# A change to a kernel

A Trainium2 kernel in raw Bass. Each change is traced through the code before it is run; then its result is given, and at the end why.

## The inputs

From the reference program:

~~~python
D_MODEL = 1024
BATCH = 1
SEQ = 256
DEPTH = 2
PLE_DIM = 256
N_EVEN = (DEPTH + 1) // 2
N_ODD = DEPTH // 2
D_FF = 2816
NORM_EPS = 1e-6
LN_EPS = 1e-5
GM_CHUNK = 128
GM_HEADS = 8
GM_HEAD_DIM = 128
GM_WIDTH = GM_HEADS * GM_HEAD_DIM
SSD_HEAD_DIM = 64
SSD_HEADS = 16
SSD_INNER = SSD_HEADS * SSD_HEAD_DIM
SSD_GROUPS = 2
SSD_STATE = 128
SSD_CONV = 4
SSD_CHUNK = 128
SSD_CONV_CH = SSD_INNER + 2 * SSD_GROUPS * SSD_STATE
HYB_IN = 2 * GM_WIDTH + SSD_INNER + SSD_CONV_CH + SSD_HEADS
HYB_OUT = GM_WIDTH + SSD_INNER
MLA_HEADS = 16
MLA_NOPE = 128
MLA_ROPE = 64
MLA_V = 128
MLA_Q_LORA = 256
MLA_KV_LORA = 128
MLA_QK = MLA_NOPE + MLA_ROPE
MLA_IN = MLA_Q_LORA + MLA_KV_LORA + MLA_ROPE
ROPE_BASE = 10000.0
ATTN_BLOCK = 128
kernel_name = "hybrid_gmlp_ssd_mla_macaron"
~~~

The reference program's inputs, by name, type and shape:

~~~text
x: float32 [1, 256, 1024]
p: float32 [2, 1, 256, 256]
positions: int32 [1, 256]
ffn1_pre_g: float32 [2, 1024]
ffn1_w_in: float32 [2, 1024, 5632]
ffn1_w_down: float32 [2, 2816, 1024]
ffn1_post_g: float32 [2, 1024]
mix_pre_g: float32 [2, 1024]
mix_post_g: float32 [2, 1024]
ffn2_pre_g: float32 [2, 1024]
ffn2_w_in: float32 [2, 1024, 5632]
ffn2_w_down: float32 [2, 2816, 1024]
ffn2_post_g: float32 [2, 1024]
ple_pre_g: float32 [2, 1024]
ple_w_gate: float32 [2, 1024, 1024]
ple_w_proj: float32 [2, 256, 1024]
ple_post_g: float32 [2, 1024]
hyb_w_in: float32 [1, 1024, 4624]
gm_ln_g: float32 [1, 1024]
gm_ln_b: float32 [1, 1024]
gm_w_s: float32 [1, 8, 128, 128]
gm_b_s: float32 [1, 8, 128]
ssd_conv_w: float32 [1, 4, 1536]
ssd_conv_b: float32 [1, 1536]
ssd_dt_bias: float32 [1, 16]
ssd_a_log: float32 [1, 16]
ssd_d: float32 [1, 16]
ssd_norm_g: float32 [1, 1024]
hyb_w_out: float32 [1, 2048, 1024]
mla_w_in: float32 [1, 1024, 448]
mla_q_norm_g: float32 [1, 256]
mla_kv_norm_g: float32 [1, 128]
mla_w_uq: float32 [1, 256, 3072]
mla_w_ukv: float32 [1, 128, 4096]
mla_w_out: float32 [1, 2048, 1024]
~~~

## The kernel

This version passes the check below. Parts that the changes do not touch are left out, as marked.

~~~python
from contextlib import ExitStack
import numpy as np
import concourse.bass as bass
from concourse import mybir
D = 1024
SEQ = 256
P = 128
D_FF = 2816
PLE = 256
BANK = 512
UNIT = 2048
RING = 3
KT = D // P
# ... lines 14 to 27 left out
STAGES = [("ffn", 0), ("hyb", 0), ("ffn", 1), ("ple", 0), ("ffn", 2), ("mla", 0), ("ffn", 3), ("ple", 1)]
N_UNITS = {"ffn": FFN_UNITS, "hyb": 26, "ple": 5, "mla": 15}
def hybrid_trunk(nc, stages, a, out):
# ... lines 31 to 35 left out
    for s, (kind, _) in enumerate(stages):
        first[s] = n_units
        n_units += N_UNITS[kind]
    NS = len(stages)
    ctx = ExitStack()
    with ctx:
        base = 16512
        at = [base]
        def place(name, shape, dt=f32, offset=None):
            size = int(np.prod(shape[1:])) * (2 if dt == bf16 else 4)
            if offset is None:
                offset = at[0]
                at[0] += (size + 31) // 32 * 32
            return nc.alloc_sbuf_tensor_at(name, shape, dt, offset=offset)
        raw = place("raw", [P, RING, UNIT])
        WH = place("WH", [P, RING, UNIT], f32r)
        WL = place("WL", [P, RING, UNIT], f32r)
        x_at = at[0]
        XH = place("XH", [P, KT, SEQ], f32r)
        XL = place("XL", [P, KT, SEQ], f32r)
        c_at = at[0]
        CH = place("CH", [P, 16, SEQ], f32r)
# ... lines 58 to 64 stand in the diff
        ident = place("ident", [P, P])
        zeros = place("zeros", [P, BANK], bf16)
        stat = place("stat", [P, 128])
        nhalf = place("nhalf", [P, 8])
        tri = place("tri", [P, P])
        cmask = place("cmask", [P, 2 * P])
        cosT = place("cosT", [P, 2, ROPE // 2])
        sinT = place("sinT", [P, 2, ROPE // 2])
        mark = place("mark", [P, 8])
# ... lines 74 to 81 left out
        gsb = place("gsb", [P, 2, D], offset=s_at + 8192)
        p_raw = place("p_raw", [P, 2, SEQ], offset=c_at + 8192)
        p_hi = place("p_hi", [P, 2, SEQ], f32r, offset=c_at + 8192 + 2048)
        p_lo = place("p_lo", [P, 2, SEQ], f32r, offset=c_at + 8192 + 4096)
        PS = ctx.enter_context(nc.psum_tensor("PS", [P, 8, BANK], f32))
        A, B, C, T = 0, 1, 2, 3
        def acc(t):
            return PS[:, 4 + 2 * t:6 + 2 * t, :]
        sems = {}
        def sem(name):
# ... lines 92 to 99 stand in the diff
        chains = {"dve_chain": 0, "pool_chain": 0}
        def link(eng, name, ins):
            chains[name] += 1
            ins.then_inc(sem(name), 1)
            eng.wait_ge(sem(name), chains[name])
        def unit_at(n, k, step):
            return n if k is None else k * step + n
        def load_unit(sp, n, k=None, step=0):
            if n >= RING:
                sp.wait_ge(sem("w_hi"), unit_at(n - RING + 1, k, step))
                sp.wait_ge(sem("w_lo"), unit_at(n - RING + 1, k, step))
            if k is None:
                src = a["stream"][n, :, :]
            else:
                src = a["stream"][bass.ds(k * step + n, 1), :, :].rearrange("a p n -> (a p) n")
            sp.dma_start(raw[:, n % RING, :], src).then_inc(sem(f"raw{n % RING}"), 16)
        def split_hi(act, n, k=None, step=0):
# ... lines 117 to 120 left out
            if n >= RING:
                act.wait_ge(sem("w_used"), unit_at(n - RING + 1, k, step))
            act.activation(WH[:, n % RING, :], raw[:, n % RING, :], ACT.Copy).then_inc(sem("w_hi"), 1)
        def split_lo(dve, n, k=None, step=0):
            if n >= n_units:
                return
            dve.wait_ge(sem("w_hi"), unit_at(n + 1, k, step))
            dve.tensor_tensor(WL[:, n % RING, :], raw[:, n % RING, :], WH[:, n % RING, :],
                              ALU.subtract).then_inc(sem("w_lo"), 1)
        def split_lo_half(eng, n, part):
            eng.wait_ge(sem("w_hi"), n + 1)
            cols = slice(part * UNIT // 2, (part + 1) * UNIT // 2)
            return eng.tensor_tensor(WL[:, n % RING, cols], raw[:, n % RING, cols], WH[:, n % RING, cols], ALU.subtract)
# ... lines 134 to 146 left out
        def tok(t):
            return slice(t * P, (t + 1) * P)
        by_pool = {first[s] + 1: s for s in range(1, NS)}
        def split_done(pe, n, k=None, step=0):
            if k is None and n in by_pool:
                pe.wait_ge(sem("w_lo_pool"), 2 * by_pool[n])
                pe.wait_ge(sem("w_lo_half"), by_pool[n])
            else:
                pe.wait_ge(sem("w_lo"), unit_at(n + 1, k, step))
# ... lines 156 to 161 left out
        def wide(pe, n, t, bank, xh, xl, kt, start, stop, done=None, k=None, step=0, middle=None):
            split_done(pe, n, k, step)
            wh = whole(WH, n).rearrange("p (k n) -> p k n", k=2)
            wl = whole(WL, n).rearrange("p (k n) -> p k n", k=2)
            for c in range(2):
                if c and middle is not None:
                    middle()
                for q in range(2):
                    ins = product(pe, PS[:, bank + c, :], xh[:, kt + q, tok(t)], xl[:, kt + q, tok(t)],
                                  wh[:, q, c * BANK:(c + 1) * BANK], wl[:, q, c * BANK:(c + 1) * BANK],
                                  start and q == 0, stop and q == 1)
                if (t, c) == (1, 1):
                    ins.then_inc(sem("w_used"), 1)
                elif done:
                    ins.then_inc(sem(done), 1)
        def col(s, t, what):
            c = (2 * s + t) * 8 + what
            return stat[:, c:c + 1]
        SQ, RS = 0, 1
        POST_RS, POST_SQ = 2, 3
        def post_factor(s):
            return 0.5 if stages[s][0] == "ffn" else 1.0
        def half(a_):
            return slice(a_ * BANK, (a_ + 1) * BANK)
# ... lines 186 to 192 stand in the diff
        def post_square(act, s, t):
            for b in range(2):
                if stages[s][0] == "ple":
                    ple_sigmoid(act, s, t, b)
            for b in range(2):
                src, ready, value = source(s, t, b)
                act.wait_ge(ready, value)
                act.activation(junk[:, t, half(b)], src, ACT.Square, scale=1.0 / 32 / post_factor(s),
                               accum_out=col(s, t, POST_SQ + b)).then_inc(sem("post_sq"), 1)
        def h_ready(eng, s, t, b=1):
            if s:
                eng.wait_ge(sem("h_new"), 4 * (s - 1) + 2 * t + b + 1)
            else:
                eng.wait_ge(sem(f"x_loaded{t}"), 16)
        def pre_square(act, s, t):
            h_ready(act, s, t)
            act.activation(junk[:, t, :], h[:, t, :], ACT.Square, scale=1.0 / 32, accum_out=col(s, t, SQ))\
               .then_inc(sem("pre_sq"), 1)
        def inverse_rms(pool, s, t):
            pool.wait_ge(sem("pre_sq"), 2 * s + t + 1)
            link(pool, "pool_chain", pool.tensor_scalar(col(s, t, RS), col(s, t, SQ), 1.0, EPS, ALU.mult, ALU.add))
            pool.tensor_tensor(col(s, t, RS), col(s, t, RS), nhalf[:, 0:1], ALU.pow).then_inc(sem("pre_rs"), 1)
        def gained(dve, s, t, b):
            src, ready, value = source(s, t, b)
            dve.wait_ge(ready, value)
# ... lines 218 to 224 stand in the diff
                                                        EPS / post_factor(s) ** 2, ALU.add, ALU.add))
            pool.tensor_tensor(col(s, t, POST_RS), col(s, t, POST_RS), nhalf[:, 0:1], ALU.pow)\
# ... lines 227 to 264 stand in the diff
            if s + 1 < NS:
# ... lines 266 to 284 stand in the diff
            m = first[s] if s < NS else n_units
            if s:
                post_square(act, s - 1, 0)
            if s == NS:
                post_square(act, s - 1, 1)
# ... lines 290 to 295 stand in the diff
                post_square(act, s - 1, 1)
            pre_square(act, s, 0)
            split_to(m + 3 if stages[s][0] == "ple" else m + 2)
            if stages[s][0] == "mla":
                return
            x_high(act, s, 1)
            pre_square(act, s, 1)
            if stages[s][0] == "ffn":
                if s == 0:
                    act.wait_ge(sem("consts"), 1)
# ... lines 306 to 327 stand in the diff
        def boundary_pool(pool, s):
            if s:
                post_inverse_rms(pool, s - 1, 0)
                if s < NS:
                    for n in (first[s], first[s] + 1):
                        split_lo_half(pool, n, 0).then_inc(sem("w_lo_pool"), 1)
                post_inverse_rms(pool, s - 1, 1)
            if s == NS:
                return
            for t in range(1 if stages[s][0] == "mla" else 2):
                inverse_rms(pool, s, t)
        def load_gains(pool, s):
# ... lines 340 to 348 stand in the diff
                return v if k is None else k * 2 + v
            def n1(d=0):
                v = 6 * f + c + 1 - d
                return v if k is None else k + v
            start = c == 0 and k is None
            width = CHUNK // 2 if half else CHUNK
            units = 1 if half else 2
            per = KT // units
            pairs = [(j, t) for j in range(2 * units) for t in range(2)]
            for j, t in lagged(range(4)) if start else pairs:
                up, part = j // units, j % units
# ... lines 360 to 365 left out
                if start and not up:
                    x_there(pe, s, t, part)
                if up and part == 0 and t == 0 and not start:
                    pe.wait_ge(sem("h_lo"), n1(1))
                if up and part == 0 and t == 1:
                    pe.wait_ge(sem("silu"), n2(0))
                bank = (C, A)[t] if up else (A, B)[t]
                for q in range(per):
                    if start and (j, t, q) == (1, 0, per - 1):
                        transpose_x(pe, s, 1, (0,))
                    kt = part * per + q
                    ins = product(pe, PS[:, bank, 0:width], XH[:, kt, tok(t)], XL[:, kt, tok(t)],
                                  wh[:, q, :], wl[:, q, :], kt == 0, kt == KT - 1)
                if t == 1:
                    ins.then_inc(sem("w_used"), 1)
                elif part == units - 1:
                    ins.then_inc(sem("up" if up else "gate"), 1)
            return n2, n1
        def ffn_down_pe(pe, g, j, t, k=None):
            wide(pe, g + j, t, 4 + 2 * t, HH, HL, 2 * j, False, False, None, k, 6)
        def ffn_transpose_pe(pe, n2, kts=4):
            for t in range(2):
                pe.wait_ge(sem("acted"), n2(t))
# ... lines 389 to 392 left out
            ins.then_inc(sem("h_tr"), 1)
        def ffn_pe(pe, s):
            f, u = stages[s][1], first[s]
# ... lines 396 to 406 left out
            n2, n1 = ffn_chunk_pe(pe, f, s, g, FULL, half=True)
# ... lines 408 to 411 left out
            pe.wait_ge(sem("h_lo"), n1())
            wide(pe, g + 4, 0, 4, TH, TL, 0, False, True, "out_done")
            ffn_down_pe(pe, g + 2, 1, 1)
            wide(pe, g + 4, 1, 6, TH, TL, 0, False, True, "out_done", middle=next_x(pe, s))
        def ffn_product_done(eng, name, f, c, t, n, k):
            if t == 0:
                eng.wait_ge(sem(name), unit_at(6 * f + c + 1, k, 1))
            else:
                eng.wait_ge(sem("w_used"), unit_at(n + 1, k, 6))
        def ffn_silu(act, s, f, c, n, k=None, width=CHUNK):
            for t in range(2):
                v = 12 * f + 2 * c + t + 1
                ffn_product_done(act, "gate", f, c, t, n, k)
                if c == 0:
                    act.wait_ge(sem("pre_rs"), 2 * s + t + 1)
                if v > 2:
                    act.wait_ge(sem("acted"), v - 2 if k is None else k * 2 + (v - 2))
                act.activation(sg[:, t, 0:width], PS[:, (A, B)[t], 0:width], ACT.Silu, scale=col(s, t, RS))\
                   .then_inc(sem("silu"), 1)
# ... lines 431 to 434 left out
        def ffn_high(act, f, c, k=None, kts=4, high=HH):
            v = 6 * f + c + 1
            act.wait_ge(sem("h_tr"), v if k is None else k + v)
            act.activation(h_tile(high, kts), h_bank(kts), ACT.Copy).then_inc(sem("h_hi"), 1)
        def ffn_low(dve, f, c, k=None, kts=4, high=HH, low=HL):
            v = 6 * f + c + 1
            dve.wait_ge(sem("h_hi"), v if k is None else k + v)
            dve.tensor_tensor(h_tile(low, kts), h_bank(kts), h_tile(high, kts), ALU.subtract)\
               .then_inc(sem("h_lo"), 1)
        def ffn_mult(dve, s, f, c, n, k=None, width=CHUNK):
            for t in range(2):
                ffn_product_done(dve, "up", f, c, t, n, k)
                if c == 0:
                    dve.wait_ge(sem("silu"), 12 * f + t + 1)
                if t == 0 and 6 * f + c > 0:
                    w = 6 * f + c
                    dve.wait_ge(sem("h_tr"), w if k is None else k + w)
                dve.scalar_tensor_tensor(act_h[:, t, 0:width], PS[:, (C, A)[t], 0:width], col(s, t, RS),
                                         sg[:, t, 0:width], ALU.mult, ALU.mult).then_inc(sem("acted"), 1)
        def ffn_act(act, s, done, split_to):
            f, u = stages[s][1], first[s]
# ... lines 456 to 474 left out
            if s + 1 < NS and stages[s + 1][0] == "ple":
                act.wait_ge(sem("p_loaded"), 16 * (stages[s + 1][1] + 1))
                act.activation(p_hi[:, :, :], p_raw[:, :, :], ACT.Copy).then_inc(sem("p_hi"), 1)
            ffn_high(act, f, FULL, kts=2, high=TH)
            split_to(g + 5)
        def ffn_dve(dve, s, done, split_to):
            f, u = stages[s][1], first[s]
# ... lines 482 to 500 left out
            if s + 1 < NS and stages[s + 1][0] == "ple":
                dve.wait_ge(sem("p_hi"), stages[s + 1][1] + 1)
                dve.tensor_tensor(p_lo[:, :, :], p_raw[:, :, :], p_hi[:, :, :], ALU.subtract)\
                   .then_inc(sem("p_lo"), 1)
            ffn_low(dve, f, FULL, kts=2, high=TH, low=TL)
        def ffn_pool(pool, s):
            if s + 1 < NS and stages[s + 1][0] == "hyb":
                hyb_early(pool)
            if s + 1 < NS and stages[s + 1][0] == "mla":
                h_ready(pool, s, 1)
                mla_early(pool)
            if s + 1 < NS and stages[s + 1][0] == "ple":
                h_ready(pool, s, 1)
                pool.dma_start(p_raw[:, :, :], a["p_t"][stages[s + 1][1]].rearrange("(k p) n -> p k n", p=P))\
                    .then_inc(sem("p_loaded"), 16)
# ... lines 516 to 526 stand in the diff
                     middle=(lambda: transpose_x(pe, s, 1)) if (j, t) == (0, 0) else None)
        def ple_sigmoid(act, s, t, b):
            i, n = stages[s][1], 2 * t + b
            if n < 3:
                act.wait_ge(sem("ple_gate"), 3 * i + n + 1)
            else:
                act.wait_ge(sem("w_used"), first[s] + 5)
            act.wait_ge(sem("pre_rs"), 2 * s + t + 1)
            act.activation(gsb[:, t, half(b)], PS[:, n, :], ACT.Sigmoid, scale=col(s, t, RS)).then_inc(sem("ple_sig"), 1)
# ... lines 536 to 542 stand in the diff
            load_table(act, ACT.Sigmoid)
        def ple_dve(dve, s, done, split_to):
            split_to(first[s] + 4)
        for name in ("p_loaded", "p_hi", "p_lo", "ple_gate", "ple_sig"):
            sem(name)
        XBC, Z, V, UU = (0, 1, 2), (3, 4), (5, 6), (7, 8)
# ... lines 549 to 568 left out
        vt = hn
        gm_g = place("gm_g", [P, GM_W], offset=c_at)
        gm_b = place("gm_b", [P, GM_W], offset=c_at + 4096)
        dt_w = place("dt_w", [P, KT, HEADS], offset=c_at + 16384)
        dt_hi = place("dt_hi", [P, KT, HEADS], f32r, offset=c_at + 16384 + 512)
        dt_lo = place("dt_lo", [P, KT, HEADS], f32r, offset=c_at + 16384 + 1024)
# ... lines 575 to 585 left out
        CW, CB, BS = smc(0, 48), smc(48, 12), smc(60, 8)
# ... lines 587 to 604 left out
        def per_head(ap, n, width):
            return ap.unsqueeze(2).broadcast_to([P, n, width])
# ... lines 607 to 612 left out
        def hyb_pe(pe, s):
            u = first[s]
            def gemm(idx, parts=(0, 1)):
# ... lines 616 to 618 left out
                for j, t in order:
# ... lines 620 to 627 left out
                    for q in range(4):
                        if (idx, j, t, q) == (0, 1, 0, 3):
                            transpose_x(pe, s, 1, (0,))
                        kt = 4 * j + q
                        ins = product(pe, PS[:, PAIR[idx] + t, :], XH[:, kt, tok(t)], XL[:, kt, tok(t)],
                                      wh[:, q, :], wl[:, q, :], kt == 0, kt == KT - 1)
                    if t == 1:
                        ins.then_inc(sem("w_used"), 1)
# ... lines 636 to 654 left out
            def cumulated(t, g):
# ... lines 656 to 663 left out
                for r in range(GH):
                    c = t * HEADS + g * GH + r
                    ins = pe.matmul(PS[:, CT + r // 4, (r % 4) * P:(r % 4 + 1) * P],
                                    DA[:, c:c + 1].broadcast_to([P, P]), tri[:, :], start=True, stop=True)
# ... lines 668 to 692 left out
            def transpose_out(src, t, done):
                for q in range(8):
                    ins = pe.transpose(PS[:, CT + q // 4, (q % 4) * P:(q % 4 + 1) * P],
                                       src[:, t, q * P:(q + 1) * P], ident[:, :])
                ins.then_inc(sem(done), 1)
            def out_unit(j, t):
# ... lines 699 to 703 left out
                wide(pe, u + 18 + j, t, 4 + 2 * t, CH, CL, 2 * j, j == 0, j == 7, "out_done" if j == 7 else None,
# ... lines 705 to 714 left out
            for kt in range(KT):
                ins = product(pe, PS[0:HEADS, P1, 0:SEQ], dt_hi[:, kt, :], dt_lo[:, kt, :], XH[:, kt, :], XL[:, kt, :],
                              kt == 0, kt == KT - 1)
# ... lines 718 to 720 left out
            for t in range(2):
                ins = pe.transpose(PS[:, P1, t * HEADS:(t + 1) * HEADS], dtT[:, tok(t)], ident[0:HEADS, 0:HEADS])
# ... lines 723 to 728 left out
            pe.matmul(PS[:, C, 32:48], tri[:, P - 1:P].broadcast_to([P, P]), DA[:, 0:HEADS], start=True, stop=True)\
# ... lines 730 to 791 left out
        def hyb_act(act, s, done, split_to):
            u = first[s]
            def evacuate(idx):
                act.wait_ge(sem("w_used"), u + 2 * idx + 2)
                if idx in XBC:
                    if idx:
                        act.wait_ge(sem("hy_trx"), idx)
                    dst, f = xt[:, :, :], ACT.Copy
# ... lines 800 to 807 left out
                if idx == 0:
                    act.wait_ge(sem("pre_rs"), 2 * s + 2)
                for t in range(2):
                    ins = act.activation(dst[:, t, :], PS[:, PAIR[idx] + t, :], f, scale=col(s, t, RS))
                ins.then_inc(sem("hy_ev"), 1)
            def first_tap(j):
# ... lines 814 to 818 left out
                for q in range(4):
                    c = 4 * j + q
                    ins = act.activation(ca[:, q, :], cx[:, c, 0:SEQ], ACT.Identity, bias=CB[:, c:c + 1],
                                         scale=CW[:, 4 * c:4 * c + 1])
# ... lines 823 to 829 left out
            def copy_xs(t):
                act.wait_ge(sem("hy_back"), t + 1)
                act.activation(xs[:, t, :], flat_pair(CT), ACT.Copy).then_inc(sem("hy_xs"), 1)
            def out_high(t, base, tr, hi):
                act.wait_ge(sem(tr), t + 1)
                act.activation(CH[:, base:base + 8, tok(t)],
                               pair(CT).rearrange("p a (k n) -> p (a k) n", n=P), ACT.Copy).then_inc(sem(hi), 1)
            split_to(u + 2)
            act.wait_ge(sem("hy_dtw"), 16)
            act.activation(dt_hi[:, :, :], dt_w[:, :, :], ACT.Copy).then_inc(sem("hy_dth"), 1)
# ... lines 840 to 877 left out
            act.activation(Btok[:, :], PS[:, C, 0:2 * P], ACT.Copy).then_inc(sem("hy_bt"), 1)
# ... lines 879 to 896 left out
            act.activation(stT[:, :, :], pair(CT), ACT.Copy).then_inc(sem("hy_stv"), 1)
# ... lines 898 to 902 left out
        def hyb_dve(dve, s, done, split_to):
# ... lines 904 to 924 left out
            def segment(t, g):
# ... lines 926 to 932 left out
                chain(dve.tensor_tensor(Eg[:, g, :, :], flat_pair(CT).rearrange("p (h l) -> p h l", h=GH),
                                        per_head(ACS[:, c:c + GH], GH, P), ALU.subtract))
                dve.tensor_scalar(Eg[:, g, :, :], Eg[:, g, :, :], 0.0, None, ALU.min).then_inc(sem("hy_seg"), 1)
            def weigh(t, g):
                n = 2 * t + g
                dve.wait_ge(sem("hy_exp"), n + 1)
                dve.tensor_tensor(Eg[:, g, :, :], Eg[:, g, :, :],
                                  cbm[:, n, :].unsqueeze(1).broadcast_to([P, GH, P]), ALU.mult)\
# ... lines 941 to 953 left out
            def normalise(c):
                dve.wait_ge(sem("hy_mv"), c + 1)
                dve.wait_ge(sem("hy_rv"), c + 1)
                for r in range(8):
                    v = vt[:, c, r * P:(r + 1) * P]
                    ins = dve.tensor_scalar(v, v, MV[:, 2 * r:2 * r + 1], RV[:, r:r + 1], ALU.subtract, ALU.mult)
# ... lines 960 to 970 left out
            def out_low(t, base, hi, lo):
                dve.wait_ge(sem(hi), t + 1)
                dve.tensor_tensor(CL[:, base:base + 8, tok(t)], pair(CT).rearrange("p a (k n) -> p (a k) n", n=P),
                                  CH[:, base:base + 8, tok(t)], ALU.subtract).then_inc(sem(lo), 1)
# ... lines 975 to 986 left out
            dve.tensor_tensor(dt_lo[:, :, :], dt_w[:, :, :], dt_hi[:, :, :], ALU.subtract).then_inc(sem("hy_dtl"), 1)
# ... lines 988 to 1003 left out
            dve.wait_ge(sem("pre_rs"), 2 * s + 2)
# ... lines 1005 to 1031 left out
            dve.tensor_tensor(DTE, ACS[:, 32:48], ACS[:, 0:HEADS], ALU.subtract).then_inc(sem("hy_dea"), 1)
# ... lines 1033 to 1045 left out
            dve.tensor_tensor(cbm[:, :, :], PS[:, T, :].rearrange("p (n l) -> p n l", l=P),
                              tri[:, :].unsqueeze(1).broadcast_to([P, 4, P]), ALU.mult).then_inc(sem("hy_cbm"), 1)
# ... lines 1048 to 1089 left out
        def hyb_early(pool):
            pool.dma_start(dt_w[:, :, :], a["dt_w"]).then_inc(sem("hy_dtw"), 16)
            pool.dma_start(sm[:, 0:68], a["hy_cols"]).then_inc(sem("hy_small"), 16)
            pool.dma_start(sm[:, 68:116], a["hy_rows"].partition_broadcast(P)).then_inc(sem("hy_small"), 16)
# ... lines 1094 to 1097 left out
        def hyb_pool(pool, s):
# ... lines 1099 to 1101 left out
            pool.dma_start(gm_g[:, :], a["gm_g"].partition_broadcast(P)).then_inc(sem("hy_gm"), 16)
            pool.dma_start(gm_b[:, :], a["gm_b"].partition_broadcast(P)).then_inc(sem("hy_gm"), 16)
# ... lines 1104 to 1119 left out
            pool.wait_ge(sem("w_used"), first[s] + 18)
            pool.dma_start(ng[:, :], a["ssd_g"].partition_broadcast(P)).then_inc(sem("hy_ng"), 16)
# ... lines 1122 to 1146 left out
        LSQ, LRS = msm[:, 0:4], msm[:, 4:8]
# ... lines 1148 to 1163 left out
        def piece_emptied(pe, n):
            for m in range(n - 1, -1, -1):
                if PIECES[m][0] == PIECES[n][0]:
                    who = PIECES[m][1]
                    pe.wait_ge(sem(DONE[who]), sum(PIECES[i][1] == who for i in range(m + 1)))
                    return
        def piece_ready(eng, s, n):
            if PIECES[n][2] is None:
                eng.wait_ge(sem("ml_X"), sum(PIECES[i][2] is None for i in range(n + 1)))
            else:
                eng.wait_ge(sem("w_used"), first[s] + PIECES[n][2] + 1)
        def piece_filled(ins, n):
            ins.then_inc(sem("ml_X" if PIECES[n][2] is None else "w_used"), 1)
        def mla_pe(pe, s):
# ... lines 1178 to 1183 left out
            for j, t in lagged(range(2)):
# ... lines 1185 to 1190 left out
                for q in range(4):
# ... lines 1192 to 1195 left out
                    kt = 4 * j + q
                    ins = product(pe, PS[:, 2 * t, 0:448], XH[:, kt, tok(t)], XL[:, kt, tok(t)],
                                  wh[:, q, 0:448], wl[:, q, 0:448], kt == 0, kt == KT - 1)
                if t == 1:
                    ins.then_inc(sem("w_used"), 1)
                elif j == 1:
                    ins.then_inc(sem("ml_in"), 1)
            def rope_queries(t):
# ... lines 1204 to 1208 left out
                for c in range(2):
                    for q in range(2):
                        ins = product(pe, PS[:, PIECES[n][0][c], :], cTH[:, q, tok(t)], cTL[:, q, tok(t)],
# ... lines 1212 to 1214 left out
            def values(t, part):
# ... lines 1216 to 1218 left out
                for c in range(2):
                    cols = slice((2 * part + c) * BANK, (2 * part + c + 1) * BANK)
                    ins = product(pe, PS[:, PIECES[n][0][c], :], cTH[:, 2, tok(t)], cTL[:, 2, tok(t)],
# ... lines 1222 to 1258 left out
            def scores(hd):
# ... lines 1260 to 1262 left out
                for t in range(2):
                    n = (t + 1) * P
                    dst = PS[:, hd % 2, t * P:t * P + n]
                    pe.matmul(dst, qT[:, hd, tok(t)], kT[:, hd, 0:n], start=True, stop=False)
                    ins = pe.matmul(dst, qrT[lo:lo + 64, hd // 2, tok(t)], krT[lo:lo + 64, 0:n], start=False, stop=True)
# ... lines 1268 to 1284 left out
            def out_unit(j, t):
                pe.wait_ge(sem("ml_Olo"), j + 1)
                wide(pe, u + 7 + j, t, 4 + 2 * t, CH, CL, 2 * j, j == 0, j == 7, "out_done" if j == 7 else None,
                     middle=next_x(pe, s) if (j, t) == (7, 1) else None)
            def wait_emptied(upto):
                pe.wait_ge(sem("ml_XA"), sum(who == "act" for _, who, _ in PIECES[:upto + 1]))
                pe.wait_ge(sem("ml_XD"), sum(who == "dve" for _, who, _ in PIECES[:upto + 1]))
# ... lines 1292 to 1330 left out
        def mla_act(act, s, done, split_to):
            u = first[s]
            split_to(u + 2)
            def latent_squares(t):
                if t == 0:
                    act.wait_ge(sem("ml_in"), 1)
                else:
                    act.wait_ge(sem("w_used"), u + 2)
                act.wait_ge(sem("pre_rs"), 2 * s + t + 1)
                act.activation(junk[:, t, 0:Q_LORA], PS[:, 2 * t, 0:Q_LORA], ACT.Square, scale=col(s, t, RS),
                               accum_out=LSQ[:, t:t + 1])
                act.activation(junk[:, t, Q_LORA:Q_LORA + KV_LORA], PS[:, 2 * t, Q_LORA:Q_LORA + KV_LORA], ACT.Square,
                               scale=col(s, t, RS), accum_out=LSQ[:, 2 + t:3 + t]).then_inc(sem("ml_sq"), 1)
            def latents_high(t):
                act.wait_ge(sem("ml_tr"), t + 1)
                act.activation(cTH[:, :, tok(t)], PS[:, 2 * t + 1, 0:384].rearrange("p (k n) -> p k n", n=P), ACT.Copy)\
                   .then_inc(sem("ml_chi"), 1)
            def take(n):
                piece_ready(act, s, n)
                empty(n, lambda dst, src: act.activation(dst, src, ACT.Copy)).then_inc(sem("ml_XA"), 1)
# ... lines 1351 to 1373 left out
            def exponentials(hd):
                act.wait_ge(sem("ml_nm"), hd + 1)
                for t in range(2):
                    p = pr[:, hd % 2, t * P:t * P + (t + 1) * P]
                    c = 2 * hd + t
                    ins = act.activation(p, p, ACT.Exp, bias=NMX[:, c:c + 1], scale=SCALE, accum_out=SUM[:, c:c + 1])
                ins.then_inc(sem("ml_exp"), 1)
            def copy_pT(hd):
# ... lines 1382 to 1384 left out
                act.activation(pT[:, hd % 2, :], PS[:, C, 0:3 * P], ACT.Copy).then_inc(sem("ml_PTe"), 1)
            exponentials(0)
            exponentials(1)
            for j in range(8):
# ... lines 1389 to 1396 left out
                act.activation(CH[:, 2 * j:2 * j + 2, :], PS[:, T, :].rearrange("p (k n) -> p k n", n=SEQ), ACT.Copy)\
                   .then_inc(sem("ml_Ohi"), 1)
            split_to(u + 15)
        def mla_dve(dve, s, done, split_to):
            u = first[s]
            def rotate(x, y, t, n, tmp):
                c = cosT[:, t, :].unsqueeze(1).broadcast_to([P, n, HALF])
                sn = sinT[:, t, :].unsqueeze(1).broadcast_to([P, n, HALF])
# ... lines 1405 to 1416 left out
                dve.tensor_tensor(y0, w, x_, ALU.subtract)
                return dve.tensor_tensor(y1, y_, z_, ALU.add)
            tmp = (ra, rb, rc, rd)
            def latents(t):
# ... lines 1421 to 1425 left out
                link(dve, "dve_chain", rotate(PS[:, 2 * t, 384:448].rearrange("p (n a h) -> p n a h", n=1, a=2),
                                              kr.unsqueeze(1), t, 1, tmp))
                for twice in range(2):
                    lo = 384 + 64 * twice
                    ins = dve.tensor_scalar(cn[:, t, lo:lo + 64], kr.rearrange("p a h -> p (a h)"), col(s, t, RS), None,
                                            ALU.mult)
                ins.then_inc(sem("ml_cn"), 1)
            def latents_low(t):
                dve.wait_ge(sem("ml_chi"), t + 1)
                dve.tensor_tensor(cTL[:, :, tok(t)], PS[:, 2 * t + 1, 0:384].rearrange("p (k n) -> p k n", n=P),
                                  cTH[:, :, tok(t)], ALU.subtract)
                dve.tensor_copy(krT[:, tok(t)], PS[:, 2 * t + 1, 384:512]).then_inc(sem("ml_krT"), 1)
# ... lines 1438 to 1447 left out
            def maxima(hd):
# ... lines 1449 to 1451 left out
                for t in range(2):
                    c = 2 * hd + t
                    n = (t + 1) * P
                    ins = dve.tensor_tensor_reduce(out=pr[:, hd % 2, t * P:t * P + n], in0=PS[:, hd % 2, t * P:t * P + n],
                                                   in1=cmask[:, 2 * P - n:2 * P], scale=1.0, scalar=-3.0e38, op0=ALU.add,
# ... lines 1457 to 1473 left out
            split_lo_half(dve, u + 2, 1).then_inc(sem("w_lo"), 1)
# ... lines 1475 to 1494 left out
            for j in range(8):
# ... lines 1496 to 1503 left out
                dve.tensor_tensor(CL[:, 2 * j:2 * j + 2, :], PS[:, T, :].rearrange("p (k n) -> p k n", n=SEQ),
                                  CH[:, 2 * j:2 * j + 2, :], ALU.subtract).then_inc(sem("ml_Olo"), 1)
            split_to(u + 14)
        def mla_early(pool):
            pool.dma_start(cg[:, 0:Q_LORA], a["q_g"].partition_broadcast(P)).then_inc(sem("ml_cg"), 16)
            pool.dma_start(cg[:, Q_LORA:Q_LORA + KV_LORA], a["kv_g"].partition_broadcast(P)).then_inc(sem("ml_cg"), 16)
        def mla_pool(pool, s):
            for t in range(2):
# ... lines 1512 to 1517 left out
                pool.tensor_scalar(both, both, col(s, t, RS), None, ALU.mult).then_inc(sem("ml_rs"), 1)
                if t == 0:
                    split_lo_half(pool, first[s] + 2, 0).then_inc(sem("ml_half"), 1)
# ... lines 1521 to 1536 left out
        def prelude_pool(pool):
# ... lines 1538 to 1540 left out
            pool.dma_start(inv[:, :], a["inv"].partition_broadcast(P)).then_inc(sem("rope_pos"), 16)
        def prelude_act(act):
# ... lines 1543 to 1546 left out
            act.activation(sh[:, :, :], ang[:, :, :], ACT.Sin, scale=0.5).then_inc(sem("rope_sin"), 1)
        def prelude_dve(dve):
# ... lines 1549 to 1558 left out
            chain(dve.tensor_scalar(turns[:, :, :], turns[:, :, :], MAGIC, None, ALU.subtract))
# ... lines 1560 to 1568 left out
        has_mla = any(kind == "mla" for kind, _ in stages)
        PES = {"ffn": ffn_pe, "ple": ple_pe, "hyb": hyb_pe, "mla": mla_pe}
        ACTS = {"ffn": ffn_act, "ple": ple_act, "hyb": hyb_act, "mla": mla_act}
        DVES = {"ffn": ffn_dve, "ple": ple_dve, "hyb": hyb_dve, "mla": mla_dve}
        POOL = {"ffn": ffn_pool, "ple": lambda pool, s: None, "hyb": hyb_pool, "mla": mla_pool}
        block = ctx.enter_context(nc.Block())
# ... lines 1575 to 1580 stand in the diff
            for n in range(2, 2 * RING):
                load_unit(sp, n)
            rounds = (n_units - 2 * RING) // RING
            with sp.Fori(0, rounds) as k:
                for j in range(RING):
                    load_unit(sp, 2 * RING + j, k, RING)
            for n in range((2 + rounds) * RING, n_units):
                load_unit(sp, n)
            for t in range(2):
                for b in range(2):
                    h_ready(sp, NS, t, b)
                    sp.dma_start(out[tok(t), half(b)], h[:, t, half(b)]).then_inc(sem("stored"), 16)
# ... lines 1593 to 1599 stand in the diff
            pool.memset(zeros[:, :], 0.0)
            link(pool, "pool_chain", pool.memset(nhalf[:, :], -0.5))
            pool.affine_select(out=ident[:, :], in_=ident[:, :], compare_op=ALU.not_equal, fill=1.0, base=0,
                               pattern=[[-1, P]], channel_multiplier=1)
            pool.affine_select(out=tri[:, :], in_=tri[:, :], compare_op=ALU.is_ge, fill=0.0, base=0,
                               pattern=[[1, P]], channel_multiplier=-1)
            pool.affine_select(out=cmask[:, P:2 * P], in_=cmask[:, P:2 * P], compare_op=ALU.is_ge, fill=NEG,
                               base=0, pattern=[[-1, P]], channel_multiplier=1).then_inc(sem("consts"), 1)
            prelude_pool(pool)
            for s, (kind, _) in enumerate(stages):
# ... lines 1610 to 1615 left out
            boundary_pool(pool, NS)
        @block.scalar
        def _(act):
            done, split_to = splitter(act, split_hi)
            split_to(0)
            for s, (kind, _) in enumerate(stages):
                boundary_act(act, s, split_to)
                ACTS[kind](act, s, done, split_to)
            boundary_act(act, NS, split_to)
        @block.vector
        def _(dve):
            done, split_to = splitter(dve, split_lo)
            for s, (kind, _) in enumerate(stages):
                boundary_dve(dve, s, done, split_to)
                DVES[kind](dve, s, done, split_to)
            boundary_dve(dve, NS, done, split_to)
        def idle_products(pe, n):
            for _ in range(n):
                pe.matmul(PS[:, 7, :], zeros[:, 0:P], zeros[:, :], start=True, stop=True)
        @block.tensor
        def _(pe):
            pe.wait_ge(sem("consts"), 1)
            idle_products(pe, 16)
            for s, (kind, _) in enumerate(stages):
                if s == 0 or stages[s - 1][0] == "ple":
# ... lines 1641 to 1644 left out
def units_of(w, kts, cols):
    K, N = w.shape
    v = w.reshape(K // (kts * P), kts, P, N // cols, cols)
    return v.transpose(3, 0, 2, 1, 4).reshape(-1, P, kts * cols)
def ffn_units(w_in, w_down):
    gate, up = w_in[:, :D_FF], w_in[:, D_FF:]
    whole = FULL * CHUNK
    out, down = [], units_of(w_down, 2, D)
    for c in range(FULL):
        for w in (gate, up):
# ... lines 1655 to 1657 left out
    for w in (gate, up):
# ... lines 1659 to 1661 left out
def hybrid_units(w_in, w_out):
# ... lines 1663 to 1665 left out
    return [units_of(c, 4, CHUNK) for c in (xbc, z, v, u)] + [units_of(w_out, 2, D)]
def mla_units(w_in, w_uq, w_ukv, w_out):
    pad = np.zeros((D, BANK - w_in.shape[1]), w_in.dtype)
    q = w_uq.reshape(Q_LORA, HEADS, NOPE + ROPE)
    kv = w_ukv.reshape(KV_LORA, HEADS, NOPE + VD)
    return [units_of(np.concatenate([w_in, pad], axis=1), 4, BANK),
            units_of(q[:, :, NOPE:].reshape(Q_LORA, HEADS * ROPE), 2, D),
            units_of(kv[:, :, NOPE:].reshape(KV_LORA, HEADS * VD), 1, UNIT),
            units_of(kv[:, :, :NOPE].reshape(KV_LORA, HEADS * NOPE), 1, UNIT),
            units_of(q[:, :, :NOPE].reshape(Q_LORA, HEADS * NOPE), 2, D),
            units_of(w_out, 2, D)]
def mixer_arrays(w):
    dt_w = w["hyb_w_in"][0][:, 2 * GM_W + SSD_IN + CONV_CH:]
    conv_w = w["ssd_conv_w"][0].T.reshape(CONV_CH // P, P, 4).transpose(1, 0, 2).reshape(P, -1)
    conv_b = w["ssd_conv_b"][0].reshape(CONV_CH // P, P).T
    inv = np.float32(1.0) / np.float32(ROPE_BASE) ** (np.arange(0, ROPE, 2, dtype=np.float32) / np.float32(ROPE))
    return {
        "dt_w": dt_w.reshape(KT, P, HEADS).transpose(1, 0, 2),
# ... lines 1684 to 1691 left out
        "positions": w["positions"][0].reshape(2, P).T,
        "inv": inv,
    }
def stream_of(stages, w):
    out = []
    for kind, i in stages:
# ... lines 1698 to 1700 left out
        elif kind == "ple":
            out.append(units_of(w["ple_w_proj"][i], 2, D))
            out.append(units_of(w["ple_w_gate"][i], 2, D))
# ... lines 1704 to 1708 left out
def gains_of(stages, w, side):
    out = []
    for n, (kind, i) in enumerate(stages):
        name = {"ffn": "ffn1" if i % 2 == 0 else "ffn2", "ple": "ple", "hyb": "mix", "mla": "mix"}[kind]
        layer = i // 2 if kind == "ffn" else 1 if kind == "mla" else i
        out.append(w[f"{name}_{side}_g"][layer])
    return np.stack(out)
def kernel(**inputs):
    import concourse.bacc as _bacc
    from concourse.bass_utils import run_bass_kernel_spmd as _run
    w = {n: np.asarray(v) for n, v in inputs.items()}
# ... lines 1720 to 1726 stand in the diff
    arrays.update(mixer_arrays(w))
    arrays = {n: np.ascontiguousarray(v) for n, v in arrays.items()}
    nc = _bacc.Bacc("TRN2", target_bir_lowering=False, num_devices=1)
    aps = {n: nc.dram_tensor(n, v.shape, mybir.dt.from_np(v.dtype), kind="ExternalInput").ap()
           for n, v in arrays.items()}
    out = nc.dram_tensor("out", (SEQ, D), mybir.dt.float32, kind="ExternalOutput").ap()
    hybrid_trunk(nc, STAGES, aps, out)
    r = _run(nc, [arrays], core_ids=[0])
    return r.results[0]["out"].reshape(1, SEQ, D)
~~~

## The check

Each version is built for the chip and then run in the instruction-level simulator with its race detector on. The run must end, and the outputs must be finite and agree with the reference within bounds. A version can fail by a data race, a semaphore race, a deadlock, NaN or inf, wrong values, a read of memory that it has not written, or a refusal by the build. The simulator fills memory that was never written with NaN and refuses most reads of bytes that still belong to an earlier tile. The race detector takes semaphore waits and drains, with what follows from them, as order. Queue order serves between TensorE's matmuls and transposes, except in the row-tile case below; on another engine it does not order a compute instruction's write after an earlier compute instruction's read, whatever the distance. It also counts as data races, when nothing orders them, two engines on one PSUM bank and 32-partition quadrant, reads included; two matmuls from different row tiles of one tiling mode into one bank and quadrant; and two Pool instructions in which different Q7 cores both read or both write the same 16 partitions, the cores being counted from each operand's start partition. A wait on an engine's compute instruction covers its earlier compute instructions. Most reads of SBUF or PSUM bytes last written under another tensor's name are refused, padding included.

## Change 1, to the kernel above

~~~diff
--- before.py
+++ after.py
@@ -58,7 +58,7 @@
         CL = place("CL", [P, 16, SEQ], f32r)
         h = place("h", [P, 2, D])
         PG = place("PG", [P, D])
-        QG = place("QG", [P, D])
+        gT = place("gT", [P, NS, KT])
         hn_at = at[0]
         hn = place("hn", [P, 2, D])
         junk = place("junk", [P, 2, D])
@@ -92,8 +92,8 @@
             if name not in sems:
                 sems[name] = ctx.enter_context(nc.semaphore(name))
             return sems[name]
-        for name in ("raw0", "raw1", "raw2", "w_hi", "w_lo", "w_used", "x_loaded0", "x_loaded1", "consts", "pg", "qg",
-                     "out_done", "ple_done", "post_sq", "post_y", "post_rs", "w_lo_pool", "w_lo_half", "h_new", "pre_sq", "pre_rs", "hn_done",
+        for name in ("raw0", "raw1", "raw2", "w_hi", "w_lo", "w_used", "x_loaded0", "x_loaded1", "consts", "pg", "gt",
+                     "out_done", "ple_done", "post_sq", "post_y", "post_rs", "w_lo_pool", "w_lo_half", "h_new", "pre_sq", "pre_rs",
                      "x_tr", "x_hi", "x_lo", "gate", "silu", "up", "acted", "h_tr", "h_hi", "h_lo",
                      "act_chain", "dve_chain", "pool_chain", "stored"):
             sem(name)
@@ -186,7 +186,7 @@
         def source(s, t, b):
             n = 2 * t + b
             if stages[s][0] == "ple":
-                return gsb[:, t, half(b)], sem("ple_done"), 4 * sum(k == "ple" for k, _ in stages[:s]) + n + 1
+                return PS[:, 4 + n, :], sem("ple_done"), 4 * sum(k == "ple" for k, _ in stages[:s]) + n + 1
             if n == 3:
                 return PS[:, 7, :], sem("w_used"), first[s] + N_UNITS[stages[s][0]]
             return PS[:, 4 + n, :], sem("out_done"), 3 * sum(k != "ple" for k, _ in stages[:s]) + n + 1
@@ -218,7 +218,7 @@
             dve.wait_ge(sem("post_sq"), 4 * s + 2 * t + b + 1)
             if (t, b) == (0, 0):
                 dve.wait_ge(sem("pg"), 16 * (s + 1))
-            dve.tensor_tensor(hn[:, t, half(b)], src, PG[:, half(b)], ALU.mult).then_inc(sem("post_y"), 1)
+            dve.tensor_tensor(src, src, PG[:, half(b)], ALU.mult).then_inc(sem("post_y"), 1)
         def post_inverse_rms(pool, s, t):
             pool.wait_ge(sem("post_sq"), 4 * s + 2 * t + 2)
             link(pool, "pool_chain", pool.tensor_scalar(col(s, t, POST_RS), col(s, t, POST_SQ), col(s, t, POST_SQ + 1),
@@ -227,38 +227,25 @@
                 .then_inc(sem("post_rs"), 1)
         def update_h(dve, s, t, b):
             dve.wait_ge(sem("post_y"), 4 * s + 2 * t + b + 1)
-            dve.scalar_tensor_tensor(h[:, t, half(b)], hn[:, t, half(b)], col(s, t, POST_RS), h[:, t, half(b)],
+            dve.scalar_tensor_tensor(h[:, t, half(b)], PS[:, 4 + 2 * t + b, :], col(s, t, POST_RS), h[:, t, half(b)],
                                      ALU.mult, ALU.add).then_inc(sem("h_new"), 1)
         def behind(dve, s, t):
-            if s >= 0:
-                if stages[s][0] == "ple":
-                    ple_product(dve, s, t, 0)
-                    ple_product(dve, s, t, 1)
-                for b in range(2):
-                    gained(dve, s, t, b)
-                dve.wait_ge(sem("post_rs"), 2 * s + t + 1)
-                if t == 1 and s + 1 < NS:
-                    dve.wait_ge(sem("w_lo_pool"), 2 * (s + 1))
-                    dve.memset(mark[:, :], 0.0).then_inc(sem("w_lo"), 1)
+            if stages[s][0] == "ple":
+                ple_product(dve, s, t, 0)
+                ple_product(dve, s, t, 1)
             for b in range(2):
-                if s >= 0:
-                    update_h(dve, s, t, b)
-                if s + 1 < NS:
-                    normed(dve, s + 1, t, b)
-        def normed(dve, s, t, b):
-            h_ready(dve, s, t, b)
-            if (t, b) == (0, 0):
-                dve.wait_ge(sem("qg"), 16 * (s + 1))
-            dve.tensor_tensor(hn[:, t, half(b)], h[:, t, half(b)], QG[:, half(b)], ALU.mult)\
-               .then_inc(sem("hn_done"), 1)
+                gained(dve, s, t, b)
+            dve.wait_ge(sem("post_rs"), 2 * s + t + 1)
+            for b in range(2):
+                update_h(dve, s, t, b)
         def x_bank(s, t, a_):
             return (2 * t if t == 0 or stages[s][0] != "ffn" else 4) + a_
         def transpose_x(pe, s, t, halves=(0, 1)):
             for a_ in halves:
-                pe.wait_ge(sem("hn_done"), 4 * s + 2 * t + a_ + 1)
+                h_ready(pe, s, t, a_)
                 for q in range(4):
                     kt = 4 * a_ + q
-                    ins = pe.transpose(PS[:, x_bank(s, t, a_), q * P:(q + 1) * P], hn[:, t, kt * P:(kt + 1) * P],
+                    ins = pe.transpose(PS[:, x_bank(s, t, a_), q * P:(q + 1) * P], h[:, t, kt * P:(kt + 1) * P],
                                        ident[:, :])
                 ins.then_inc(sem("x_tr"), 1)
         def next_x(pe, s):
@@ -266,19 +253,23 @@
                 return lambda: transpose_x(pe, s + 1, 0)
         def x_there(pe, s, t, a_):
             pe.wait_ge(sem("x_lo"), 4 * s + 2 * t + a_ + 1)
-        def x_half(tile, t, a_):
-            return tile[:, 4 * a_:4 * a_ + 4, tok(t)]
-        def x_psum(s, t, a_):
-            return PS[:, x_bank(s, t, a_), :].rearrange("p (k n) -> p k n", n=P)
+        def x_psum(s, t, kt):
+            return PS[:, x_bank(s, t, kt // 4), (kt % 4) * P:(kt % 4 + 1) * P]
+        def gain(s, kt):
+            return gT[:, s, kt:kt + 1]
         def x_high(act, s, t, halves=(0, 1)):
             for a_ in halves:
                 act.wait_ge(sem("x_tr"), 4 * s + 2 * t + a_ + 1)
-                act.activation(x_half(XH, t, a_), x_psum(s, t, a_), ACT.Copy).then_inc(sem("x_hi"), 1)
+                for kt in range(4 * a_, 4 * a_ + 4):
+                    act.activation(XH[:, kt, tok(t)], x_psum(s, t, kt), ACT.Copy, scale=gain(s, kt))\
+                       .then_inc(sem("x_hi"), 1)
         def x_low(dve, s, t):
             for a_ in range(2):
-                dve.wait_ge(sem("x_hi"), 4 * s + 2 * t + a_ + 1)
-                dve.tensor_tensor(x_half(XL, t, a_), x_psum(s, t, a_), x_half(XH, t, a_), ALU.subtract)\
-                   .then_inc(sem("x_lo"), 1)
+                for kt in range(4 * a_, 4 * a_ + 4):
+                    dve.wait_ge(sem("x_hi"), 16 * s + 8 * t + kt + 1)
+                    ins = dve.scalar_tensor_tensor(XL[:, kt, tok(t)], x_psum(s, t, kt), gain(s, kt), XH[:, kt, tok(t)],
+                                                   ALU.mult, ALU.subtract)
+                ins.then_inc(sem("x_lo"), 1)
         def load_table(act, func):
             act.activation(mark[:, 4:5], nhalf[:, 0:1], func)
         def boundary_act(act, s, split_to):
@@ -290,6 +281,8 @@
                 return
             if s:
                 split_to(m + 1)
+            else:
+                act.wait_ge(sem("gt"), 16)
             x_high(act, s, 0)
             split_to(m + 1)
             if s:
@@ -306,22 +299,33 @@
                 load_table(act, ACT.Silu)
         def boundary_dve(dve, s, done, split_to):
             m = first[s] if s < NS else n_units
-            behind(dve, s - 1, 0)
+            early = s and s < NS and stages[s - 1][0] != "ple"
+            if early:
+                split_lo_half(dve, m, 1)
+            if s:
+                behind(dve, s - 1, 0)
             if s == NS:
                 behind(dve, s - 1, 1)
                 return
             if s:
                 dve.wait_ge(sem("w_lo_pool"), 2 * s - 1)
-                split_lo_half(dve, m, 1).then_inc(sem("w_lo"), 1)
+                if early:
+                    dve.memset(mark[:, :], 0.0).then_inc(sem("w_lo"), 1)
+                else:
+                    split_lo_half(dve, m, 1).then_inc(sem("w_lo"), 1)
                 done[0] = m + 1
+            else:
+                dve.wait_ge(sem("gt"), 16)
             split_to(m)
             x_low(dve, s, 0)
             if s:
                 split_lo_half(dve, m + 1, 1).then_inc(sem("w_lo_half"), 1)
                 done[0] = m + 2
+                behind(dve, s - 1, 1)
+                dve.wait_ge(sem("w_lo_pool"), 2 * s)
+                dve.memset(mark[:, :], 0.0).then_inc(sem("w_lo"), 1)
             else:
                 split_to(m + 1)
-            behind(dve, s - 1, 1)
             x_low(dve, s, 1)
             if stages[s][0] != "mla":
                 split_to(m + 2)
@@ -340,9 +344,6 @@
             if s:
                 pool.wait_ge(sem("post_y"), 4 * s)
             pool.dma_start(PG[:, :], a["post_g"][s, :].partition_broadcast(P)).then_inc(sem("pg"), 16)
-            if s + 1 < NS:
-                pool.wait_ge(sem("hn_done"), 4 * s + 4)
-                pool.dma_start(QG[:, :], a["pre_g"][s + 1, :].partition_broadcast(P)).then_inc(sem("qg"), 16)
         def ffn_chunk_pe(pe, f, s, g, c, k=None, half=False):
             def n2(t):
                 v = 12 * f + 2 * c + t + 1
@@ -516,11 +517,11 @@
         def ple_pe(pe, s):
             i, u = stages[s][1], first[s]
             pe.wait_ge(sem("p_lo"), i + 1)
-            for t in range(2):
-                pe.wait_ge(sem("post_sq"), 4 * (s - 1) + 2 * t + 2)
-                pe.wait_ge(sem("post_y"), 4 * (s - 1) + 2 * t + 2)
-                wide(pe, u, t, 4 + 2 * t, p_hi, p_lo, 0, True, True)
-            for j, t in [(0, 0), (0, 1), (1, 0), (2, 0), (3, 0), (1, 1), (2, 1), (3, 1)]:
+            for j, t in [(-1, 0), (0, 0), (-1, 1), (0, 1), (1, 0), (2, 0), (3, 0), (1, 1), (2, 1), (3, 1)]:
+                if j < 0:
+                    h_ready(pe, s, t)
+                    wide(pe, u, t, 4 + 2 * t, p_hi, p_lo, 0, True, True)
+                    continue
                 if j == 0:
                     x_there(pe, s, t, 1)
                 wide(pe, u + 1 + j, t, 2 * t, XH, XL, 2 * j, j == 0, j == 3, "ple_gate" if j == 3 else None,
@@ -536,7 +537,7 @@
         def ple_product(dve, s, t, b):
             n = 2 * t + b
             dve.wait_ge(sem("ple_sig"), 4 * stages[s][1] + n + 1)
-            dve.tensor_tensor(gsb[:, t, half(b)], PS[:, 4 + n, :], gsb[:, t, half(b)], ALU.mult)\
+            dve.tensor_tensor(PS[:, 4 + n, :], PS[:, 4 + n, :], gsb[:, t, half(b)], ALU.mult)\
                .then_inc(sem("ple_done"), 1)
         def ple_act(act, s, done, split_to):
             split_to(first[s] + 4)
@@ -1575,6 +1576,7 @@
         @block.sync
         def _(sp):
             sp.dma_start(h[:, 0, :], a["x"][tok(0), :]).then_inc(sem("x_loaded0"), 16)
+            sp.dma_start(gT[:, :, :], a["pre_gt"]).then_inc(sem("gt"), 16)
             load_unit(sp, 0)
             load_unit(sp, 1)
             sp.dma_start(h[:, 1, :], a["x"][tok(1), :]).then_inc(sem("x_loaded1"), 16)
@@ -1593,7 +1595,6 @@
             sp.wait_ge(sem("stored"), 64)
         @block.gpsimd
         def _(pool):
-            pool.dma_start(QG[:, :], a["pre_g"][0, :].partition_broadcast(P)).then_inc(sem("qg"), 16)
             pool.memset(ident[:, :], 0.0)
             pool.memset(tri[:, :], 1.0)
             pool.memset(cmask[:, :], 0.0)
@@ -1720,7 +1721,7 @@
     arrays = {
         "x": w["x"][0],
         "stream": stream_of(STAGES, w),
-        "pre_g": gains_of(STAGES, w, "pre"),
+        "pre_gt": gains_of(STAGES, w, "pre").reshape(len(STAGES), KT, P).transpose(2, 0, 1),
         "post_g": gains_of(STAGES, w, "post"),
         "p_t": w["p"][:, 0].transpose(0, 2, 1),
     }
~~~

### Trace

1. Hunks in order.
   - QG gives way to gT [P, NS, KT]. `qg` and `hn_done` go and `gt` arrives.
   - `source` for ple returns PSUM bank 4+n.
   - `gained` multiplies in place in `src`, and `update_h` reads the PSUM bank.
   - `behind` loses its `w_lo` memset and `normed`. `transpose_x` reads h behind `h_ready`.
   - `x_high` and `x_low` run per kt with a gain column, so `x_hi` counts 16 per stage.
   - `boundary_act` and `boundary_dve` wait for `gt` at s == 0.
   - `boundary_dve` splits its half of unit m early after a non-ple stage, and the memset of `mark` for unit m+1 now follows `behind(dve, s - 1, 1)`.
   - `load_gains` drops QG. `ple_pe` interleaves the projection with the gate. `ple_product` writes PSUM.
   - sync loads gT, and the host array is transposed.

2. gT contents. `reshape(8, 8, 128).transpose(2, 0, 1)` gives [P, stage, kt], so element (p, s, kt) is gain kt*128+p. After the transpose the partition is the feature, so the scale column is right. One DMA writes it, and both readers wait `gt` >= 16 at s == 0. Closed.

3. `x_hi` counts. For s=0, t=0, kt=0 the wait is 1. For s=3, t=1, kt=5 it is 48+8+6 = 62. The last, s=7, t=1, kt=7, is 128. Activations increment in the order 8 per (s, t), so the counts agree. `x_lo` still rises once per half, 4 per stage, matching `x_there`.

4. Is h overwritten while TensorE transposes it? Stage s+1's transposes feed x_tr, x_hi and x_lo, then the products. The next `update_h` waits `post_y`, which lies behind those products. Ordered.

5. In-place PSUM. `gained` waits `post_sq` 4s+2t+b+1, so the square has read the bank. `update_h` waits `post_y`. For an ffn stage, the transposes of t=1 go into banks 4 and 5 behind `h_ready(s, 1, a_)`, at least 4(s-1)+3, after both t=0 updates. Closed. In `ple_pe`, bank 4+2t is written after `h_ready(pe, s, t)` with b=1, so both banks of that t have been read.

6. Does the ple order stall? (-1,0) needs h_new of t=0. (0,0) uses unit u+1 and transposes t=1 in the middle, which needs h_new of t=1. ScalarE reaches `post_square(1)` before its `split_to(m + 3)`, whose `w_used` need is m+1. (-1,1) supplies that once h is ready, without x(1). No cycle.

7. The early half. `split_lo_half(dve, m, 1)` waits `w_hi` >= m+1, for which ScalarE waited `w_used` >= m-2, so the WL slot is free. The `w_lo` increment stays behind `w_lo_pool` 2s-1 and covers the earlier DVE instruction. ScalarE supplies `w_hi` m+1 at the latest in `split_to(m + 1)` after `post_square(0)`, which asks only for TensorE's output. No cycle.

8. The moved memset is `dve.memset(mark[:, :], 0.0).then_inc(sem("w_lo"), 1)`. It writes all eight columns. ScalarE also writes `mark[:, 4:5]` in `load_table`. What orders the two?
   - Before the change the memset stood in `behind(s-1, 1)` ahead of `update_h`, so `h_new` covered it. `pre_square(act, s, 1)` waits `h_new`, and `load_table(act, ACT.Silu)` follows it.
   - After the change DVE runs `behind(dve, s - 1, 1)`, raising `h_new` to 4s, then the `w_lo_pool` wait, then the memset, then `x_low(dve, s, 1)`.

9. Take s=2 (ffn), m=first[2]. ScalarE runs `split_to(m + 2)`, `x_high(act, 2, 1)`, `pre_square(act, 2, 1)`, `load_table`.
   - `split_to(m + 2)` waits `w_used` m, and the raw load of m+2, which itself waited `w_lo` >= m. The memset is increment m+2, so this does not include it.
   - `x_high` waits `x_tr`. TensorE's transposes wait `h_new` up to 8, before the memset. Unit m+1 is in `by_pool`, so its products wait `w_lo_pool` and `w_lo_half`, both ahead of the memset.
   - Could the unseen second half transpose follow unit m+2, which needs `w_lo` m+3? That increment comes after `x_low(dve, 2, 1)`, which needs `x_high(2, 1)` and so both transposes. It would be a cycle, so this route cannot order them.
   - `pre_square` waits `h_new` 8, again before the memset.

   Nothing carries the memset to ScalarE before the table load. DVE's following wait on `x_hi` comes after the memset, so the reverse order is absent too: the memset never waits for `load_table`. Two engines write `mark[:, 4:5]` unordered. The same holds at s=4 and s=6.

10. The ple table load comes after `split_to(first[s] + 4)`. Raw unit m+4 waited `w_lo` >= m+2, so that one is ordered. The early memset at unit m precedes `update_h` of t=1, so `h_new` still covers it.

11. Idle products. `idle_products` writes bank 7, and a stage after a ple stage may issue them under a wait in lines left out. Bank 7 now holds the ple product until `update_h`, so this is a further risk, but the deciding wait is unseen.

12. Weighing. Counts, gains and the ple order hold, and no deadlock is found. The unordered writes to `mark` do not harm values, as nobody reads them, but between two engines the detector counts order only through waits and drains. They exist on every schedule from the first ffn stage after the start. The forecast is a data race on `mark`, with bank 7 as a second possible one.

Verdict before the run: it fails with a data race (chance of passing: 12 in 100).

### Result

The version failed with a data race.

~~~text
PsumBankConflict: PSUM bank conflict (core 0): DVE READ(PS) and the earlier Activation READ(PS) both use PSUM bank 0, partitions 0-31, and nothing orders them: the earlier instruction is Activation instruction #5 and engine DVE is only synchronized with Activation instructions through #2.
Prior Instruction I-452 : ACT Activation out=[dt.float32r@XH_52_set+768:[[2048, 128], [1, 128]]] in=[dt.float32@PS_set+384:[[4096, 128], [1, 128]], 0, dt.float32@gT_58_set+3:[[64, 128], [1, 1]], 0] func=ActivationFunctionType.Copy  update:S[x_hi]++1
Current Instruction I-1559 : DVE TensorScalarPtr wait:S[x_hi]>=1 out=[dt.float32r@XL_53_set:[[2048, 128], [1, 128]]] in=[dt.float32@PS_set:[[4096, 128], [1, 128]], dt.float32@gT_58_set:[[64, 128], [1, 1]], dt.float32r@XH_52_set:[[2048, 128], [1, 128]]] op0=AluOpType.mult reverse0=False op1=AluOpType.subtract reverse1=False apply_transpose=False is_tensor_scalar_addr=False is_scalar_tensor_tensor=True is_tensor_tensor_scan=False negate_second_output=False 
Prior Instruction Traceback:
  File 
~~~

## Trying a fix

DVE's subtract for kt 0 reads PSUM bank 0 after `x_hi` >= 1, while ScalarE's copy for kt 3 (`PS_set+384`, instruction #5) still reads that bank; DVE knows ScalarE only through #2. The new per-kt `x_hi` increment and wait set it off: four kt slices share one bank and its partitions, and reads collide too. The traceback is cut. A repair can hold DVE until ScalarE's fourth read of the half; one increment per half does so and restores the old counts. Steps 8 and 9 stand: the moved memset races `load_table` on `mark[:, 4:5]`, so the memsets need other columns. For step 11, bank 3 suits the idle products: an order that formerly freed bank 7 also follows `ple_sig`, hence ScalarE's read of bank 3.

~~~diff
--- before.py
+++ after.py
@@ -262,10 +262,10 @@
                 act.wait_ge(sem("x_tr"), 4 * s + 2 * t + a_ + 1)
                 for kt in range(4 * a_, 4 * a_ + 4):
-                    act.activation(XH[:, kt, tok(t)], x_psum(s, t, kt), ACT.Copy, scale=gain(s, kt))\
-                       .then_inc(sem("x_hi"), 1)
+                    ins = act.activation(XH[:, kt, tok(t)], x_psum(s, t, kt), ACT.Copy, scale=gain(s, kt))
+                ins.then_inc(sem("x_hi"), 1)
         def x_low(dve, s, t):
             for a_ in range(2):
+                dve.wait_ge(sem("x_hi"), 4 * s + 2 * t + a_ + 1)
                 for kt in range(4 * a_, 4 * a_ + 4):
-                    dve.wait_ge(sem("x_hi"), 16 * s + 8 * t + kt + 1)
                     ins = dve.scalar_tensor_tensor(XL[:, kt, tok(t)], x_psum(s, t, kt), gain(s, kt), XH[:, kt, tok(t)],
                                                    ALU.mult, ALU.subtract)
@@ -311,5 +311,5 @@
                 dve.wait_ge(sem("w_lo_pool"), 2 * s - 1)
                 if early:
-                    dve.memset(mark[:, :], 0.0).then_inc(sem("w_lo"), 1)
+                    dve.memset(mark[:, 0:4], 0.0).then_inc(sem("w_lo"), 1)
                 else:
                     split_lo_half(dve, m, 1).then_inc(sem("w_lo"), 1)
@@ -324,5 +324,5 @@
                 behind(dve, s - 1, 1)
                 dve.wait_ge(sem("w_lo_pool"), 2 * s)
-                dve.memset(mark[:, :], 0.0).then_inc(sem("w_lo"), 1)
+                dve.memset(mark[:, 0:4], 0.0).then_inc(sem("w_lo"), 1)
             else:
                 split_to(m + 1)
@@ -1633,5 +1633,5 @@
         def idle_products(pe, n):
             for _ in range(n):
-                pe.matmul(PS[:, 7, :], zeros[:, 0:P], zeros[:, :], start=True, stop=True)
+                pe.matmul(PS[:, 3, :], zeros[:, 0:P], zeros[:, :], start=True, stop=True)
         @block.tensor
         def _(pe):
~~~

The wait for a half now covers all four ScalarE reads of its bank, and the two halves use different banks. `x_hi` rises four times a stage again, so any left-out wait on it keeps its meaning. The memsets miss column 4. Bank 3 is free at the start and after a ple stage's sigmoids. The remaining risk is a left-out wait that released banks 4 to 7 after `post_y`, now too early for `update_h`; the message stopped at stage 0 and could hide it. Chance of passing: 75 in 100.

The patched version passed the check.

The pass confirms that the bank 0 conflict is gone; the patched version was not run on a chip. The patch cures the fault and keeps the gain columns, but gives up the handover per kt within a half. The narrower memsets and the idle products in bank 3 were not tested alone, so neither is proven. The bank 3 argument, stated as fact, is a guess about left-out waits. No further place to mend shows.

## Why change 1 failed

The check in the statement counts as a data race, when nothing orders them, two engines on one PSUM bank and 32-partition quadrant, reads included; here the two read disjoint columns. Before the change, one activation read the whole half and raised `x_hi` once, and `x_low` waited for that.

The Trainium skill's PSUM page says the chip raises `PSUM_COLLISION` for such reads by ScalarE and VectorE, and that they mostly return wrong data. On a chip the failing version is harmed whenever the two overlap.

The trace in hindsight. The forecast of a data race before the run was right, but its cause was not the one reported: the trace blamed `mark`, while the message names bank 0. The decisive miss is step 3. Its numbers recount correctly, but it closes on "the counts agree" and never asks which bank the four kt slices share.

The `mark` race of steps 8 and 9 is likely in the failing version, which stopped before it could show: among the printed waits, nothing carries the memset to `load_table`. In the patched version the memsets write columns 0 to 3 and `load_table` writes column 4, so the two no longer meet.

Step 11 rests on left-out lines. The patched version moved the idle products to bank 3, so its pass does not show whether bank 7 was at fault.

To carry over. When one instruction over a PSUM bank is cut into several with a semaphore count for each, check that waits order each of the other engine's accesses to the same bank and 32-partition quadrant before or after every slice, even if both only read disjoint columns. Here a wait for the last slice of the half does so.
